# A change to a kernel

A Trainium2 kernel in raw Bass. Each change is traced through the code before it is run; then its result is given, and at the end why.

## The inputs

From the reference program:

~~~python
D_MODEL = 1024
BATCH = 1
SEQ = 256
DEPTH = 2
DEC_BATCH = 8
DEC_SEQ = 8
PAST_LEN = 1024
PAGE_SIZE = 128
N_EVEN = (DEPTH + 1) // 2
N_ODD = DEPTH // 2
H_A = 8
DK_A = 32
DV_A = 64
QK_A = H_A * 2 * DK_A
W_A = H_A * DV_A
A_COLS = 2 * QK_A + W_A
H_B = 8
N_B = 64
W_B = H_B * N_B
LORA_W = 64
LORA_A = 64
LORA_G = 128
B_COLS = 3 * W_B + LORA_W + LORA_A + LORA_G
IN_COLS_EVEN = A_COLS + B_COLS
MIX_EVEN = W_A + W_B
CHUNK = 128
G_C = 8
E_C = 2 * D_MODEL
CG = E_C // G_C
D_FF = 2816
N_EXPERTS = 8
TOP_K = 2
D_FF_E = 1408
Q_BLOCK = 128
RMS_EPS = 1e-6
LN_EPS = 1e-5
LNX_EPS = 64e-5
NEG_INF = -1e30
kernel_name = 'hybrid_diffattn_rwkv7_gmlp_moe_step'
~~~

The reference program's inputs, by name, type and shape:

~~~text
x_prompt: float32 [1, 256, 1024]
x_sample: float32 [8, 8, 1024]
cache_k: float32 [1, 80, 128, 8, 64]
cache_v: float32 [1, 80, 128, 8, 64]
state_wkv: float32 [1, 8, 8, 64, 64]
state_shift: float32 [1, 8, 1792]
page_table: int32 [8, 8]
c_prompt: float32 [1, 1024]
c_sample: float32 [8, 1024]
w_mod: float32 [2, 1024, 6144]
b_mod: float32 [2, 6144]
norm1_g: float32 [2, 1024]
norm2_g: float32 [2, 1024]
final_g: float32 [1024]
w_in_e: float32 [1, 1024, 3328]
w_out_e: float32 [1, 1024, 1024]
lam_q1: float32 [1, 32]
lam_k1: float32 [1, 32]
lam_q2: float32 [1, 32]
lam_k2: float32 [1, 32]
subln_g: float32 [1, 64]
mu_b: float32 [1, 1792]
w0: float32 [1, 512]
w_up: float32 [1, 64, 512]
a0: float32 [1, 512]
a_up: float32 [1, 64, 512]
g_up: float32 [1, 128, 512]
k_k: float32 [1, 512]
k_a: float32 [1, 512]
r_k: float32 [1, 8, 64]
lnx_g: float32 [1, 512]
lnx_b: float32 [1, 512]
w_in_o: float32 [1, 1024, 4096]
lnv_g: float32 [1, 2048]
lnv_b: float32 [1, 2048]
w_s: float32 [1, 8, 128, 128]
b_s: float32 [1, 8, 128]
w_out_o: float32 [1, 2048, 1024]
ffn_gate: float32 [1, 1024, 2816]
ffn_up: float32 [1, 1024, 2816]
ffn_down: float32 [1, 2816, 1024]
router_w: float32 [1, 1024, 8]
router_b: float32 [1, 8]
exp_gate: float32 [1, 8, 1024, 1408]
exp_up: float32 [1, 8, 1024, 1408]
exp_down: float32 [1, 8, 1408, 1024]
~~~

## The kernel

This version passes the check below. Parts that the changes do not touch are left out, as marked.

~~~python
import math
from contextlib import ExitStack
import concourse.bass as bass
import numpy as np
from concourse import mybir
F32 = mybir.dt.float32
F32R = mybir.dt.float32r
I32 = mybir.dt.int32
ALU = mybir.AluOpType
ACT = mybir.ActivationFunctionType
AX = mybir.AxisListType
ds = bass.ds
P = 128
# ... lines 14 to 29 left out
CAP = 128
# ... lines 31 to 78 left out
    def __init__(self, sem, names, base=0):
        self.sem, self.names, self.base = sem, names, base
# ... lines 81 to 95 left out
    f = np.arange(P)[None, :]
    c = {}
    c["ident"] = (p == f)
    c["block64"] = (p // 64 == f // 64)
    g = np.arange(RC)[None, :]
    r = p % RC
    c["ident32"] = (r == g)
    c["low16"] = (g < r) & (g // 16 == r // 16)
    c["up16"] = (r < g) & (g // 16 == r // 16)
    c["up16incl"] = (r <= g) & (g // 16 == r // 16)
    c["up32off"] = (r < g) & (g // 16 != r // 16)
    c["up32"] = (r < g)
    c["up32incl"] = (r <= g)
    c["evenodd"] = ((p // 16) % 2 == np.arange(2)[None, :])
    c["up"] = (p < f)
    c["upincl"] = (p <= f)
    c["upincl8"] = (p <= f) & (p // DS == f // DS)
    c["iota"] = f + 0 * p
    c["halfsum"] = (f[:, 0:32] == p // 64)
    c["halfcast"] = (f // 64 == p % 32)
    e = np.arange(64)[None, :]
    c["lower_e"] = (e % 8 < e // 8) & (p >= 0)
    c["slope"] = np.exp2(-8.0 * np.arange(1, H + 1) / H)[None, :] / SCALE + 0 * p
    c["rowmask"] = (p // 32 == np.arange(4)[None, :])
    c["map0"] = ((p // DS) % 2 == 0)
    c["map1"] = ((p // DS) % 2 == 1)
    c["token"] = p + P * np.arange(3)[None, :]
    c["valid"] = np.stack([np.ones(P), np.ones(P), np.arange(P) < TS], 1)
    hq = (p // 16) * DS + p % DS
    c["pairsum"] = (hq == np.arange(64)[None, :])
    c["sumheads"] = (p % DS == np.arange(DS)[None, :])
    return {k: np.ascontiguousarray(v.astype(np.float32)) for k, v in c.items()}
def attention_constants():
    q = np.arange(P)[:, None]
    k = np.arange(TP)[None, :]
    dist = np.stack([np.where(k <= q + P * b, k - (q + P * b), -1e30) for b in range(2)], 1)
    r = np.arange(P)
    head, qs = r // 16, r % DS
    slope = np.exp2(-8.0 * (head + 1) / H)[:, None]
    pos = np.arange(PAST + DS)[None, :]
    qp = (PAST + qs)[:, None]
    bias = np.where(pos <= qp, -slope * np.abs(qp - pos), -1e30)
    rows = np.arange(P) % 64
    own = (rows[:, None] // DS == np.arange(512)[None, :] // DV)
    return np.concatenate([dist.reshape(P, -1), bias, own], 1).astype(np.float32)
def scan_mask():
    t = np.arange(T)
    keep = np.where(t < TP, t % RC != 0, (t - TP) % DS != 0)
    return np.ascontiguousarray(np.broadcast_to(np.tile(keep, 4), (P, 4 * T)).astype(np.float32))
def build(nc, a, o):
    ctx = ExitStack()
    with ctx:
        program(nc, ctx, a, o)
def program(nc, ctx, a, o):
    def sb(name, shape, dt=F32):
        return ctx.enter_context(nc.sbuf_tensor(name, shape, dt))
    def sem(name):
        return ctx.enter_context(nc.semaphore(name))
    ring = sb("ring", [P, RING, SLOT])
    xT = sb("xT", [P, KT, T])
    hT = sb("hT", [P, KT, T])
    modT = sb("modT", [P, 2, 48, NC_])
    bmod = sb("bmod", [P, 2, 48])
    gains = sb("gains", [P, 5, KT])
    const_cols = const_columns()
    n_const = sum(v.shape[1] for v in const_cols.values())
    consts = sb("consts", [P, n_const])
    cst, at = {}, 0
    for name, v in const_cols.items():
        cst[name] = consts[:, at:at + v.shape[1]]
        at += v.shape[1]
    ones = sb("ones", [P, P])
    cT = sb("cT", [P, KT, 32])
    gsc = sb("gsc", [P, KT, NC_])
    rstd = sb("rstd", [P, T])
    ptab = sb("ptab", [1, NB * NPG], I32)
    small = sb("small", [P, 64])
    colsE = sb("colsE", [P, 74])
    modrow = sb("modrow", [P, 2 * P])
    gtmp = sb("gtmp", [P, TS])
    lamw = sb("lamw", [P, 4, DK])
    shift_out = sb("shift_out", [P, 14, NC_])
    rounds_i = sb("rounds_i", [P, 2], I32)
    row_at = sb("row_at", [P, 1], I32)
    n_arena = nc.sbuf_bytes_remaining // 4 - 8
    with nc.sbuf_tensor("arena", [P, n_arena], F32) as arena:
        pass
    def split_tensor(name, at, *shape):
        assert at + int(np.prod(shape)) <= n_arena
        with ExitStack() as place:
            if at:
                place.enter_context(nc.sbuf_tensor(f"below_{name}", [P, at], F32))
            return place.enter_context(nc.sbuf_tensor(name, [P, *shape], F32R))
    hid_hi, hid_lo = (split_tensor(n, x * FT * T, FT, T) for x, n in enumerate(("hid_hi", "hid_lo")))
    at_split = 2 * FT * T
    wsplit = split_tensor("wsplit", at_split, 4 * SLOT)
    at_um = at_split + 4 * KT * 256
    at_sgate = at_split + 4 * SLOT
    at_hx = at_um + 2 * EC + 392
    assert at_hx >= at_sgate + 2 * T
    hx_hi, hx_lo = (split_tensor(n, at_hx + x * KT * T, KT, T) for x, n in enumerate(("hx_hi", "hx_lo")))
    at_htmp = at_hx + 2 * KT * T
    gx_hi, gx_lo = (split_tensor(n, at_um + x * KT * T, KT, T) for x, n in enumerate(("gx_hi", "gx_lo")))
    at_lnv = at_um + 2 * KT * T
    um_hi = split_tensor("um_hi", at_lnv, EC // P, T)
    um_lo = split_tensor("um_lo", 0, EC // P, T)
    ps = ctx.enter_context(nc.psum_tensor("ps", [P, 8, 512], F32))
    class Area:
        def __init__(self, at=0):
            self.at = at
        def take(self, *shape):
            n = int(np.prod(shape))
            v = arena[:, self.at:self.at + n]
            self.at += n
            assert self.at <= n_arena, (self.at, n_arena)
            if len(shape) == 2:
                v = v.rearrange("p (a b) -> p a b", b=shape[1])
            elif len(shape) == 3:
                v = v.rearrange("p (a b c) -> p a b c", b=shape[1], c=shape[2])
            return v
    ident, block64 = cst["ident"], cst["block64"]
    mu, w0c, a0c, kkc, kac, rkc, lgc, lbc, sgc, lamv = (
        colsE[:, 0:14], colsE[:, 14:18], colsE[:, 18:22], colsE[:, 22:26], colsE[:, 26:30],
        colsE[:, 30:34], colsE[:, 34:38], colsE[:, 38:42], colsE[:, 42:43], colsE[:, 43:44])
    landed = [sem(f"weights_landed{s}") for s in range(RING)]
    chunk_done, chunk_read = sem("chunk_done"), sem("chunk_read")
    inputs_in, consts_in, cond_in = sem("inputs_in"), sem("consts_in"), sem("conditions_in")
    attn_consts_in = sem("attention_constants_in")
    stores = sem("stores")
    def slot(g0, k):
        return (g0 + k) % RING
    def use(g0, k, i):
        return i + (g0 + k) // RING
    def wait_weights(eng, g0, k, i):
        eng.wait_ge(landed[slot(g0, k)], 16 * (use(g0, k, i) + 1))
    def wait_psum(eng, g0, c):
        eng.wait_ge(chunk_read, c + (g0 + 1))
    def wait_done(eng, g0, c):
        eng.wait_ge(chunk_done, c + (g0 + 1 + DONE0))
    def pbank(g0, k):
        return 2 * ((g0 + k) % 2)
    def slot_view(g0, k, kt, n):
        return ring[:, slot(g0, k), 0:kt * n].rearrange("p (k n) -> p k n", n=n)
    hi_ready, lo_ready = sem("weights_hi"), sem("weights_lo")
    def parts(s0, k, kt, n, stride=SLOT):
        at = ((s0 + k) % 2) * stride
        return [wsplit[:, x + at:x + at + kt * n].rearrange("p (k n) -> p k n", n=n)
                for x in (0, 2 * stride)]
    def split_hi(eng, copy, g0, s0, c, k, i, kt, n, stride=SLOT):
        wait_weights(eng, g0, k, i)
        eng.wait_ge(chunk_done, c + (g0 - 1 + DONE0))
        copy(parts(s0, k, kt, n, stride)[0], slot_view(g0, k, kt, n)).then_inc(hi_ready, 1)
    def split_lo(eng, g0, s0, c, k, i, kt, n, stride=SLOT):
        eng.wait_ge(hi_ready, c + (s0 + 1))
        hi, lo = parts(s0, k, kt, n, stride)
        eng.tensor_tensor(lo, slot_view(g0, k, kt, n), hi.bitcast(F32), ALU.subtract
                          ).then_inc(lo_ready, 1)
    def split_both(dve, g0, s0, n_chunks, kt, n, stride=SLOT):
        def body(c, k, i):
            split_hi(dve, nc.vector.tensor_copy, g0, s0, c, k, i, kt, n, stride)
            split_lo(dve, g0, s0, c, k, i, kt, n, stride)
        by_four(dve, n_chunks, body)
    def act_copy(out, in_):
        return nc.scalar.activation(out, in_, ACT.Copy)
    def split_hi_all(act, g0, s0, n_chunks, kt, n, stride=SLOT):
        by_four(act, n_chunks, lambda c, k, i: split_hi(act, act_copy, g0, s0, c, k, i, kt, n, stride))
    def split_lo_all(pool, g0, s0, n_chunks, kt, n, stride=SLOT):
# ... lines 263 to 459 left out
    def residual_vector(dve, g0, n_chunks, tiles, gate_layer, gate, nm, before=None):
# ... lines 461 to 924 left out
        first = isinstance(i, int) and i == 0
# ... lines 926 to 1574 left out
        for cc in range(0 if part else 4):
# ... lines 1576 to 1896 left out
        dve.drain()
        for n in range(3):
            rows = P if n < 2 else TS
            nc.vector.bn_aggr(aggr[0:rows, n, 0:2], stats[0:rows, n, :, :])
        dve.drain()
        parts_ = ((slice(0, P), slice(0, 2)), (slice(0, TS), slice(2, 3)))
        for rows, n in parts_:
            last = nc.vector.tensor_scalar(aggr[rows, n, 1:2], aggr[rows, n, 1:2], LN_EPS, None,
                                           ALU.add)
        last.then_inc(lnv_var, 1)
        in_o_lo(dve, N_V + 1)
        dve.wait_ge(lnv_root, 1)
        for rows, n in parts_:
            nc.vector.reciprocal(aggr[rows, n, 1:2], aggr[rows, n, 1:2])
        dve.drain()
        for rows, n in parts_:
            last = nc.vector.scalar_tensor_tensor(aggr[rows, n, 2:3], aggr[rows, n, 0:1], -1.0,
                                                  aggr[rows, n, 1:2], ALU.mult, ALU.mult)
        last.then_inc(lnv_scale, 1)
        for half in range(2):
            cols = slice(half * (EC // 2), (half + 1) * (EC // 2))
            for n in range(2):
                dve.wait_ge(v_centred, 3 * half + n + 1)
                nc.vector.tensor_tensor(vtk[:, n, cols], vtk[:, n, cols], lnvg[:, cols], ALU.mult)
            in_o_lo(dve, N_V + 2 + half)
            dve.drain()
            for n in range(2):
                last = nc.vector.tensor_tensor(vtk[:, n, cols], vtk[:, n, cols], lnvb[:, cols],
                                               ALU.add)
            last.then_inc(v_ready, 1)
    def v_norm_sample(pool):
        for half in range(2):
            cols = slice(half * (EC // 2), (half + 1) * (EC // 2))
            v = vtk[0:TS, 2, cols]
            pool.wait_ge(v_centred, 3 * half + 3)
            nc.gpsimd.tensor_tensor(v, v, lnvg[0:TS, cols], ALU.mult)
            pool.drain()
            nc.gpsimd.tensor_tensor(v, v, lnvb[0:TS, cols], ALU.add).then_inc(v_ready_sample, 1)
    def gated_vector(dve, step):
        for m in GATED_IN[step]:
            dve.wait_ge(mixed_mm, m + 1)
            nc.vector.tensor_tensor(mtmp[:, m % 2, :], ps[:, 4 + m % 4, 0:T], bsB[:, m // 2, :],
                                    ALU.add).then_inc(mixed_rd, 1)
            dve.drain()
            dve.wait_ge(chunk_read, G_IN_O + N_V + m // 2 + 1 + READ0)
            nc.vector.tensor_tensor(uT[:, m, :], uT[:, m, :], mtmp[:, m % 2, :], ALU.mult
                                    ).then_inc(gated, 1)
        for m in GATED_IN[step]:
            dve.wait_ge(gated_hi, m + 1)
            nc.vector.tensor_tensor(um_lo[:, m, :], uT[:, m, :], um_hi[:, m, :].bitcast(F32),
                                    ALU.subtract).then_inc(gated_lo, 1)
    def mixed_vector(dve):
        for step in range(3, 8):
            if step < 7:
                in_o_lo(dve, N_V + step + 1)
            else:
                split_lo(dve, G_OUT_O, S_OUT_O, 0, 0, 0, *out_o_kn)
            gated_vector(dve, step)
        gated_vector(dve, 8)
        split_lo(dve, G_OUT_O, S_OUT_O, 1, 1, 0, *out_o_kn)
    gated, gated_hi, gated_lo = sem("gated"), sem("gated_hi"), sem("gated_lo")
    ESLOTS = 3
    wexp = split_tensor("wexp", 0, 2 * ESLOTS * SLOT)
    at_he = 2 * ESLOTS * SLOT
    he_hi, he_lo = (split_tensor(n, at_he + x * FE * CAP, FE, CAP)
                    for x, n in enumerate(("he_hi", "he_lo")))
    at_xg = at_he + 2 * FE * CAP
    xg_hi, xg_lo = (split_tensor(n, at_xg + x * KT * CAP, KT, CAP)
                    for x, n in enumerate(("xg_hi", "xg_lo")))
    at_ye = at_xg + 2 * KT * CAP
    ye_hi, ye_lo = (split_tensor(n, at_ye + x * D, D) for x, n in enumerate(("ye_hi", "ye_lo")))
    at_pt = at_ye + 2 * D
    PT = split_tensor("slots_to_tokens", at_pt, T)
    Psel = split_tensor("tokens_to_slots", at_pt + T, 3, CAP)
    aE = Area(at_pt + T + 3 * CAP)
    sel = aE.take(3, NE + 1)
    gate = aE.take(3, NE + 1)
    rank = aE.take(3, NE + 1)
    gslot = aE.take(1)
    at_hidden = aE.at
# ... lines 1977 to 1982 stand in the diff
    rw = aQ.take(KT, NE)
    rbB = aQ.take(NE)
    lgT = aQ.take(T)
    lg = aQ.take(3, NE)
    ex = aQ.take(3, NE)
    cmpA = aQ.take(3, 64)
    cmpB = aQ.take(3, 64)
    beaten = aQ.take(3, NE)
    tot = aQ.take(NE)
    r1 = aQ.take(3)
    r2 = aQ.take(3)
    rounds_f = aQ.take(2)
    assert aQ.at <= at_hidden + DFE
    router_in = sem("router_loads")
    h2_row, h2_stored = sem("token_rows_copied"), sem("token_rows_stored")
    rows_landed = sem("expert_rows_landed")
    rt_pe = Steps(sem("router_pe"), ["logits", "lgtok", "h2a", "h2b", "h2c", "rank", "total"])
    rt_act = Steps(sem("router_act"), ["lgT", "exp"])
    rt_dve = Steps(sem("router_dve"), ["max", "gate", "rounds"])
    EX0, EX_DVE, EX_ACT = 2, 3, 1
    ex_pe = Steps(sem("expert_pe"), ["scatterA", "scatterB", "turned", "rows", "rows_turned"], EX0)
    ex_dve = Steps(sem("expert_dve"), ["accA", "accB", "select", "rows", "xg_lo"], EX_DVE)
    ex_act = Steps(sem("expert_act"), ["PT", "xg_hi"], EX_ACT)
    silu_e, hid_e = sem("expert_silu"), sem("expert_hidden")
    turned_e = sem("hidden_turned")
    turned_hi, turned_lo = sem("hidden_turned_hi"), sem("hidden_turned_lo")
    ye_hi_done, ye_lo_done = sem("expert_out_hi"), sem("expert_out_lo")
    def router_loads(pool):
        pool.wait_ge(x_ready, 4)
        pool.dma_start(rw[:, :, :], a["router_w"]).then_inc(router_in, 16)
        pool.dma_start(rbB, a["router_b"].partition_broadcast(P)).then_inc(router_in, 16)
    def router_tensor(pe):
        pe.wait_ge(router_in, 32)
        nm = norms[3]
        for q in range(KT):
            pe.wait_ge(h_samp, 2 * nm.n + 1 + q // 4)
            pe.wait_ge(h_high_tile, KT * nm.n + q + 1)
            mm = nc.tensor.matmul(ps[0:NE, 0, 0:T], rw[:, q, :], hT[:, q, :], start=q == 0,
                                  stop=q == KT - 1)
        mm.then_inc(rt_pe.sem, 1)
        pe.wait_ge(rt_act.sem, rt_act.at("lgT"))
        for n in range(3):
            rows = P if n < 2 else TS
            mm = nc.tensor.transpose(ps[0:rows, 1, n * NE:n * NE + NE], lgT[0:NE, n * P:n * P + rows],
                                     ident[0:NE, 0:NE])
        mm.then_inc(rt_pe.sem, 1)
        for n, name in enumerate("abc"):
            rows = P if n < 2 else TS
            for q in range(KT):
                mm = nc.tensor.transpose(ps[0:rows, 2 + 2 * n + q // 4, (q % 4) * P:(q % 4) * P + P],
                                         hT[:, q, n * P:n * P + rows], ident)
            mm.then_inc(rt_pe.sem, 1)
        pe.wait_ge(rt_dve.sem, rt_dve.at("gate"))
        chosen = lambda a, b: sel[:, a:b, 0:NE]
        by_block = lambda a, b: ps[:, 0, a * NE:b * NE].rearrange("p (n e) -> p n e", e=NE)
        nc.tensor.matmul(by_block(0, 3), cst["up"], chosen(0, 3), start=True, stop=False)
        nc.tensor.matmul(by_block(1, 3), ones[:, :], chosen(0, 1).to_broadcast([P, 2, NE]), start=False,
                         stop=False)
        nc.tensor.matmul(by_block(2, 3), ones[:, :], chosen(1, 2), start=False, stop=True
                         ).then_inc(rt_pe.sem, 1)
        nc.tensor.matmul(ps[:, 1, 4 * NE:7 * NE].rearrange("p (n e) -> p n e", e=NE), ones[:, :], chosen(0, 3), start=True, stop=True
                         ).then_inc(rt_pe.sem, 1)
    def router_scalar(act):
        act.wait_ge(rt_pe.sem, rt_pe.at("logits"))
        nc.scalar.activation(lgT[0:NE, :], ps[0:NE, 0, 0:T], ACT.Copy).then_inc(rt_act.sem, 1)
        act.wait_ge(rt_dve.sem, rt_dve.at("max"))
        nc.scalar.activation(ex[:, :, :], ex[:, :, :], ACT.Exp).then_inc(rt_act.sem, 1)
        for n, name in enumerate("abc"):
            rows = P if n < 2 else TS
            act.wait_ge(rt_pe.sem, rt_pe.at("h2" + name))
            nc.scalar.activation(h2_rows[0:rows, n, :].rearrange("p (a b) -> p a b", a=2),
                                 ps[0:rows, 2 + 2 * n:4 + 2 * n, :], ACT.Copy
                                 ).then_inc(h2_row, 1)
    def token_rows_store(pool):
        for n in range(3):
            rows = P if n < 2 else TS
            pool.wait_ge(h2_row, n + 1)
# ... lines 2060 to 2065 stand in the diff
        token_rows_store(pool)
        pool.wait_ge(ex_dve.sem, 2)
        expert_rows(pool)
        def body(e, t):
            pool.wait_ge(ex_dve.sem, ex_dve.at("rows", t))
            expert_rows(pool)
        each_expert(pool, body)
    def router_vector(dve):
        dve.wait_ge(router_in, 32)
        nc.vector.memset(lg[:, :, :], 0.0)
        dve.drain()
        expert_lo(dve, 1, 0)
        dve.wait_ge(rt_pe.sem, rt_pe.at("lgtok"))
        b3 = rbB.unsqueeze(1)
        nc.vector.tensor_tensor(lg[:, 0:2, :], ps[:, 1, 0:2 * NE].rearrange("p (n e) -> p n e", e=NE),
                                b3.to_broadcast([P, 2, NE]), ALU.add)
        nc.vector.tensor_tensor(lg[0:TS, 2, :], ps[0:TS, 1, 2 * NE:3 * NE], rbB[0:TS, :], ALU.add)
        dve.drain()
        nc.vector.tensor_reduce(r1, lg[:, :, :], AX.X, ALU.max)
        dve.drain()
        nc.vector.tensor_tensor(ex[:, :, :], lg[:, :, :], r1.unsqueeze(2).to_broadcast([P, 3, NE]),
                                ALU.subtract).then_inc(rt_dve.sem, 1)
        full = [P, 3, NE, NE]
        mine = lg[:, :, :].unsqueeze(3).to_broadcast(full)
        other = lg[:, :, :].unsqueeze(2).to_broadcast(full)
        c4 = cmpA[:, :, :].rearrange("p n (e f) -> p n e f", f=NE)
        d4 = cmpB[:, :, :].rearrange("p n (e f) -> p n e f", f=NE)
        nc.vector.tensor_tensor(c4, other, mine, ALU.is_gt)
        nc.vector.tensor_tensor(d4, other, mine, ALU.is_equal)
        dve.drain()
        nc.vector.tensor_tensor(cmpB[:, :, :], cmpB[:, :, :],
                                cst["lower_e"].unsqueeze(1).to_broadcast([P, 3, 64]), ALU.mult)
        dve.drain()
        nc.vector.tensor_tensor(cmpA[:, :, :], cmpA[:, :, :], cmpB[:, :, :], ALU.add)
        dve.drain()
        nc.vector.tensor_reduce(beaten[:, :, :], c4, AX.X, ALU.add)
        dve.drain()
        nc.vector.tensor_scalar(sel[:, :, 0:NE], beaten[:, :, :], 1.5, None, ALU.is_lt)
        dve.drain()
        nc.vector.tensor_tensor(sel[:, :, 0:NE], sel[:, :, 0:NE],
                                cst["valid"].unsqueeze(2).to_broadcast([P, 3, NE]), ALU.mult)
        dve.wait_ge(rt_act.sem, rt_act.at("exp"))
        dve.drain()
        nc.vector.tensor_scalar(beaten[:, :, :], beaten[:, :, :], 1.5, None, ALU.is_lt)
        dve.drain()
        nc.vector.tensor_tensor(ex[:, :, :], ex[:, :, :], beaten[:, :, :], ALU.mult)
        dve.drain()
        nc.vector.tensor_reduce(r2, ex[:, :, :], AX.X, ALU.add)
        dve.drain()
        nc.vector.reciprocal(r2, r2)
        dve.drain()
        nc.vector.tensor_tensor(gate[:, :, 0:NE], ex[:, :, :], r2.unsqueeze(2).to_broadcast([P, 3, NE]),
                                ALU.mult).then_inc(rt_dve.sem, 1)
        dve.wait_ge(rt_pe.sem, rt_pe.at("rank"))
        nc.vector.tensor_copy(rank[:, :, 0:NE], ps[:, 0, 0:3 * NE].rearrange("p (n e) -> p n e", e=NE))
        dve.drain()
        select_vector(dve, 0)
        dve.wait_ge(rt_pe.sem, rt_pe.at("total"))
        nc.vector.tensor_reduce(beaten[:, 0, :], ps[:, 1, 4 * NE:7 * NE].rearrange("p (n e) -> p e n", e=NE),
                                AX.X, ALU.add)
        dve.drain()
        nc.vector.tensor_reduce(tot[:, 0:1], beaten[:, 0, :], AX.X, ALU.max)
        nc.vector.tensor_copy(sel[:, :, NE:NE + 1], sel[:, :, 0:1])
        nc.vector.tensor_copy(gate[:, :, NE:NE + 1], gate[:, :, 0:1])
        nc.vector.tensor_scalar(rank[:, :, NE:NE + 1], rank[:, :, 0:1], -float(CAP), None, ALU.add)
        dve.drain()
        nc.vector.tensor_scalar(rounds_f[:, 0:1], tot[:, 0:1], CAP + 0.5, 1.0, ALU.is_gt, ALU.add)
        nc.vector.tensor_scalar(rounds_f[:, 1:2], tot[:, 0:1], 2 * CAP + 0.5, None, ALU.is_gt)
        dve.drain()
        nc.vector.tensor_tensor(rounds_i[:, 0:1], rounds_f[:, 0:1], rounds_f[:, 1:2], ALU.add
                                ).then_inc(rt_dve.sem, 1)
        dve.wait_ge(ex_pe.sem, 1)
        rows_vector()
    def rounds(eng):
        eng.wait_ge(rt_dve.sem, rt_dve.at("rounds"))
        return eng.value_load(rounds_i[0:1, 0:1], min_val=1, max_val=3)
    def each_expert(eng, body, after_round=None):
        n = rounds(eng)
        with eng.Fori(0, n) as r:
            with eng.Fori(0, NE) as e:
                body(e, r * NE + e)
            if after_round is not None:
                after_round()
    S_BASE = [len([g for g in range(G_EXP) if g % RING == s]) for s in range(RING)]
    def expert_slot(j):
        return (G_EXP + j) % RING
    def expert_use(j, turn):
        s = expert_slot(j)
        per = len([q for q in range(N_EXP) if expert_slot(q) == s])
        before = len([q for q in range(j) if expert_slot(q) == s])
        return turn * per + (S_BASE[s] + before + 1)
    def expert_parts(j, kt, n):
        at = ((j + 1) % ESLOTS) * 2 * SLOT
        return [wexp[:, x + at:x + at + kt * n].rearrange("p (k n) -> p k n", n=n) for x in (0, SLOT)]
    def expert_flat(j):
        at = ((j + 1) % ESLOTS) * 2 * SLOT
        return [wexp[:, x + at:x + at + SLOT] for x in (0, SLOT)]
    def expert_hi(act, j, t):
        act.wait_ge(landed[expert_slot(j)], 16 * expert_use(j, t))
        if j >= 2:
            act.wait_ge(chunk_done, N_EXP * t + (G_EXP + j - ESLOTS + 1 + DONE0))
        elif j == 1:
            act.wait_ge(chunk_done, G_EXP + DONE0)
        act_copy(expert_flat(j)[0], ring[:, expert_slot(j), :]).then_inc(hi_ready, 1)
    lo_exp = sem("expert_weights_lo")
    def expert_lo(eng, j, t):
        eng.wait_ge(hi_ready, N_EXP * t + (S_EXP + j + 1))
        hi, lo = expert_flat(j)
        eng.tensor_tensor(lo, ring[:, expert_slot(j), :], hi.bitcast(F32), ALU.subtract
                          ).then_inc(lo_exp, 1)
    psT = ps[:, 4:6, :].rearrange("p b n -> p (b n)")
    TURNS = ((0, 1), (2, 3, 4), (5, 6, 7), (8, 9, 10))
    def turned_at(g):
        return (g[0] % 8) * P, (g[0] % 8 + len(g)) * P
    def first_experts_low(dve):
        def before(m):
            if m == KT - 1:
                expert_lo(dve, 0, 0)
        return before
    def experts_zero(pool):
        pool.wait_ge(x_ready, 4)
        nc.gpsimd.memset(ye_hi[:, :].bitcast(F32), 0.0)
        nc.gpsimd.memset(ye_lo[:, :].bitcast(F32), 0.0)
# ... lines 2189 to 2194 stand in the diff
            rows = P if n < 2 else TS
            mm = nc.tensor.matmul(ps[:, 7, 8:9], Psel[0:rows, n, :].bitcast(F32), cst["token"][0:rows, n:n + 1],
                                  start=n == 0, stop=n == 2)
        mm.then_inc(ex_pe.sem, 1)
    def turn_rows():
        for q in range(KT):
            mm = nc.tensor.transpose(ps[:, 6 + q // 4, (q % 4) * CAP:(q % 4) * CAP + CAP],
                                     rows_in[:, q * P:q * P + P], ident)
        mm.then_inc(ex_pe.sem, 1)
    def scatter_tensor(hf, done, bank=4):
        for q in range(4):
            m = 4 * hf + q
            nc.tensor.matmul(ps[:, bank + q, 0:T], ye_hi[:, m * P:m * P + P], PT[:, :], start=True,
                             stop=False)
            mm = nc.tensor.matmul(ps[:, bank + q, 0:T], ye_lo[:, m * P:m * P + P], PT[:, :],
                                  start=False, stop=True)
        mm.then_inc(done, 1)
    def turn_hidden(g):
        for x in g:
            c = (x % 8) * P
            mm = nc.tensor.transpose(psT[:, c:c + P], hidden[:, x * P:x * P + P], ident)
        mm.then_inc(turned_e, 1)
    def expert_tensor(pe):
        pe.wait_ge(ex_dve.sem, 1)
        pe.wait_ge(h2_row, 3)
        expert_row_ids()
        pe.wait_ge(ex_dve.sem, 2)
        pe.wait_ge(rows_landed, 16)
        turn_rows()
        def chunk(j, t):
            pe.wait_ge(lo_exp, N_EXP * t + (j + 1))
        def body(e, t):
            pe.wait_ge(ex_act.sem, 2 * t + EX_ACT)
            pe.wait_ge(ex_dve.sem, 5 * t + EX_DVE)
            for j in range(N_EG):
                chunk(j, t)
                pe.wait_ge(hid_e, 4 * t + (j // 2 + 1))
                if j < 4:
                    pe.wait_ge(ye_hi_done, 4 * t + (j + 1))
                    pe.wait_ge(ye_lo_done, 4 * t + (j + 1))
                hi, lo = expert_parts(j, KT, FCOL)
                out = ps[:, j % 4, 0:FCOL]
                for q in range(KT):
                    nc.tensor.matmul(out, xg_hi[:, q, :], hi[:, q, :], start=q == 0, stop=False)
                    nc.tensor.matmul(out, xg_hi[:, q, :], lo[:, q, :], start=False, stop=False)
                    mm = nc.tensor.matmul(out, xg_lo[:, q, :], hi[:, q, :], start=False,
                                          stop=q == KT - 1)
                mm.then_inc(chunk_done, 1)
                if j == 0:
                    scatter_tensor(0, ex_pe.sem)
                if j == 1:
                    pe.wait_ge(ex_dve.sem, ex_dve.at("accA", t))
                    scatter_tensor(1, ex_pe.sem)
                if j == 2:
                    pe.wait_ge(ex_dve.sem, ex_dve.at("accB", t))
                    for n in range(3):
                        rows = P if n < 2 else TS
                        nc.tensor.transpose(ps[:, 6, n * P:n * P + rows],
                                            Psel[0:rows, n, :].bitcast(F32), ident[0:rows, 0:rows])
                    for n in range(3):
                        rows = P if n < 2 else TS
                        mm = nc.tensor.matmul(ps[:, 7, 0:1], Psel[0:rows, n, :].bitcast(F32),
                                              gate[0:rows, n, ds(e, 1)], start=n == 0, stop=n == 2)
                    mm.then_inc(ex_pe.sem, 1)
                if j == 3:
                    pe.wait_ge(hid_e, 4 * t + (0 + 1 + 2))
                    turn_hidden(TURNS[0])
                if j == 4:
                    pe.wait_ge(ex_act.sem, ex_act.at("PT", t))
                    pe.wait_ge(ex_dve.sem, ex_dve.at("select", t))
                    expert_row_ids()
                if j == 5:
                    pe.wait_ge(hid_e, 4 * t + (1 + 1 + 2))
                    pe.wait_ge(turned_lo, 4 * t + 1)
                    turn_hidden(TURNS[1])
            pe.wait_ge(hid_e, 4 * t + (2 + 1 + 2))
            pe.wait_ge(turned_lo, 4 * t + 2)
            turn_hidden(TURNS[2])
            pe.wait_ge(hid_e, 4 * t + (3 + 1 + 2))
            turn_hidden(TURNS[3])
            for j in range(N_EG, N_EXP):
                m = j - N_EG
                chunk(j, t)
                hi, lo = expert_parts(j, FE, 256)
                out = ps[:, m, 0:256]
                for q in range(FE):
                    if m == 0 and q in (5, 8):
                        pe.wait_ge(turned_lo, 4 * t + (3 if q == 5 else 4))
                    mm = three_passes(out, (he_hi[:, q, :], he_lo[:, q, :]),
                                      (hi[:, q, :], lo[:, q, :]), q == 0, q == FE - 1)
                mm.then_inc(chunk_done, 1)
                if m == 0:
                    pe.wait_ge(ex_dve.sem, ex_dve.at("rows", t))
                    pe.wait_ge(rows_landed, 16 * t + 32)
                    turn_rows()
        each_expert(pe, body)
        pe.wait_ge(ye_zero, 1)
        pe.wait_ge(last_ye, 2)
        pe.wait_ge(ex_act.sem, EX_ACT)
        scatter_tensor(0, last_pe)
        scatter_tensor(1, last_pe, 0)
    ye_zero, last_ye, last_pe = sem("ye_zero"), sem("last_ye"), sem("last_scatter")
    def tokens_hi_scalar():
        nc.scalar.activation(xg_hi[:, :, :].rearrange("p (a k) c -> p a (k c)", a=2),
                             ps[:, 6:8, :], ACT.Copy).then_inc(ex_act.sem, 1)
    def turned_scalar(act, n, t):
        act.wait_ge(turned_e, 4 * t + (n + 1))
        g = TURNS[n]
        lo, up = turned_at(g)
        nc.scalar.activation(he_hi[:, g[0]:g[-1] + 1, :].rearrange("p a c -> p (a c)"),
                             psT[:, lo:up], ACT.Copy).then_inc(turned_hi, 1)
    def expert_out_scalar(act, m, t):
        act.wait_ge(chunk_done, N_EXP * t + (G_EXP + N_EG + m + 1 + DONE0))
        nc.scalar.activation(ye_hi[:, m * 256:m * 256 + 256], ps[:, m, 0:256], ACT.Identity,
                             scale=gslot).then_inc(ye_hi_done, 1)
    def expert_scalar(act):
        act.drain().then_inc(ye_hi_done, 4)
        act.wait_ge(ye_zero, 1)
        act.wait_ge(rt_dve.sem, rt_dve.at("rounds"))
        act.wait_ge(ex_pe.sem, 2)
        tokens_hi_scalar()
        def body(e, t):
            expert_hi(act, 2, t)
            for j in range(N_EG):
                if j % 2 == 0:
                    act.wait_ge(chunk_done, N_EXP * t + (G_EXP + j + 1 + DONE0))
                    c = (j // 2) * FCOL
                    nc.scalar.activation(hidden[:, c:c + FCOL], ps[:, j % 4, 0:FCOL], ACT.Silu
                                         ).then_inc(silu_e, 1)
                if j == 7:
                    break
                expert_hi(act, j + 3, t)
                if j == 2:
                    act.wait_ge(ex_pe.sem, ex_pe.at("turned", t))
                    nc.scalar.activation(gslot, ps[:, 7, 0:1], ACT.Copy)
                    nc.scalar.activation(PT[:, :], ps[:, 6, 0:T], ACT.Copy).then_inc(ex_act.sem, 1)
                if j == 3:
                    turned_scalar(act, 0, t)
                if j == 5:
                    turned_scalar(act, 1, t)
            turned_scalar(act, 2, t)
            turned_scalar(act, 3, t)
            expert_hi(act, 10, t)
            expert_out_scalar(act, 0, t)
            expert_hi(act, 11, t)
            act.wait_ge(ex_pe.sem, ex_pe.at("rows_turned", t))
            tokens_hi_scalar()
            expert_out_scalar(act, 1, t)
            expert_hi(act, 12, t)
            expert_out_scalar(act, 2, t)
            expert_hi(act, 13, t)
            expert_out_scalar(act, 3, t)
        each_expert(act, body)
        act.drain().then_inc(last_ye, 1)
    def select_vector(dve, e):
        for n in range(3):
            last = nc.vector.tensor_scalar(Psel[:, n, :], cst["iota"], rank[:, n, ds(e, 1)],
# ... lines 2352 to 2358 stand in the diff
    def tokens_lo_vector(dve, at):
        dve.wait_ge(ex_act.sem, at)
        nc.vector.tensor_tensor(xg_lo[:, :, :].rearrange("p (a k) c -> p a (k c)", a=2),
                                ps[:, 6:8, :],
                                xg_hi[:, :, :].bitcast(F32).rearrange("p (a k) c -> p a (k c)", a=2),
                                ALU.subtract).then_inc(ex_dve.sem, 1)
    def turned_vector(dve, n, t):
        dve.wait_ge(turned_hi, 4 * t + (n + 1))
        g = TURNS[n]
        lo, up = turned_at(g)
        flat = "p a c -> p (a c)"
        nc.vector.tensor_tensor(he_lo[:, g[0]:g[-1] + 1, :].rearrange(flat), psT[:, lo:up],
                                he_hi[:, g[0]:g[-1] + 1, :].bitcast(F32).rearrange(flat),
                                ALU.subtract).then_inc(turned_lo, 1)
    def hidden_vector(dve, n, t):
        dve.wait_ge(silu_e, 4 * t + (n + 1))
        dve.wait_ge(chunk_done, N_EXP * t + (G_EXP + 2 * n + 1 + 1 + DONE0))
        h = hidden[:, n * FCOL:n * FCOL + FCOL]
        nc.vector.tensor_tensor(h, h, ps[:, 2 * (n % 2) + 1, 0:FCOL], ALU.mult).then_inc(hid_e, 1)
    def expert_out_vector(dve, m, t):
        dve.wait_ge(ye_hi_done, 4 * t + (m + 1 + 4))
        cols = slice(m * 256, m * 256 + 256)
        nc.vector.scalar_tensor_tensor(ye_lo[:, cols], ps[:, m, 0:256], gslot,
                                       ye_hi[:, cols].bitcast(F32), ALU.mult, ALU.subtract
                                       ).then_inc(ye_lo_done, 1)
    def expert_vector(dve):
        dve.drain().then_inc(hid_e, 2)
        dve.drain().then_inc(ye_lo_done, 4)
        tokens_lo_vector(dve, EX_ACT)
        dve.wait_ge(ye_zero, 1)
        def body(e, t):
            expert_lo(dve, 2, t)
            for j in range(N_EG):
                if j % 2:
                    hidden_vector(dve, j // 2, t)
                if j < 2:
                    dve.wait_ge(ex_pe.sem, ex_pe.at("scatterA" if j == 0 else "scatterB", t))
                    accumulate_vector(j).then_inc(ex_dve.sem, 1)
                if j == 2:
                    dve.wait_ge(ex_pe.sem, ex_pe.at("turned", t))
                    select_vector(dve, e + 1)
                if j == 5:
                    dve.wait_ge(ex_pe.sem, ex_pe.at("rows", t))
                    rows_vector()
                if j == 7:
                    break
                expert_lo(dve, j + 3, t)
                if j == 3:
                    turned_vector(dve, 0, t)
                if j == 5:
                    turned_vector(dve, 1, t)
            turned_vector(dve, 2, t)
            turned_vector(dve, 3, t)
            expert_lo(dve, 10, t)
            expert_out_vector(dve, 0, t)
            expert_lo(dve, 11, t)
            tokens_lo_vector(dve, ex_act.at("xg_hi", t))
            expert_out_vector(dve, 1, t)
            expert_lo(dve, 12, t)
            expert_out_vector(dve, 2, t)
            expert_out_vector(dve, 3, t)
            expert_lo(dve, 13, t)
        def after_round():
            dve.drain()
            nc.vector.tensor_scalar(rank[:, :, :], rank[:, :, :], -float(CAP), None, ALU.add)
            dve.drain()
        each_expert(dve, body, after_round)
        dve.drain().then_inc(last_ye, 1)
        for half in range(2):
            k4 = slice(4 * half, 4 * half + 4)
            dve.wait_ge(last_pe, half + 1)
            accumulate_vector(half, 0 if half else 4)
            dve.drain()
            accs = acc[:, k4, TP:T].rearrange("p k (b s) -> p k b s", s=DS)
            g = modT[:, 1, G2 + 4 * half:G2 + 4 * half + 4, 1:NC_]
            nc.vector.tensor_tensor(accs, accs, g.unsqueeze(3).to_broadcast([P, 4, NB, DS]), ALU.mult)
            dve.drain()
            nc.vector.tensor_tensor(xT[:, k4, TP:T], xT[:, k4, TP:T], acc[:, k4, TP:T], ALU.add)
            for m in range(4 * half, 4 * half + 4):
                nc.vector.scalar_tensor_tensor(xT[:, m, 0:TP], acc[:, m, 0:TP],
# ... lines 2439 to 2752 left out
~~~

## The check

Each version is built for the chip and then run in the instruction-level simulator with its race detector on. The run must end, and the outputs must be finite and agree with the reference within bounds. A version can fail by a data race, a semaphore race, a deadlock, NaN or inf, wrong values, a read of memory that it has not written, or a refusal by the build. The simulator fills memory that was never written with NaN and refuses most reads of bytes that still belong to an earlier tile.

## Change 1, to the kernel above

~~~diff
--- before.py
+++ after.py
@@ -1977,6 +1977,7 @@
     hidden = aE.take(DFE)
     h2_rows = aE.take(3, D)
     rows_in = aE.take(D)
+    row_id, zero_id = aE.take(1), aE.take(1)
     h2_store = nc.dram_tensor("token_rows", [T, D], F32).ap()
     acc = hT
     aQ = Area(at_hidden)
@@ -2060,6 +2061,8 @@
             pool.dma_start(h2_store[n * P:n * P + rows, :], h2_rows[0:rows, n, :]).then_inc(h2_stored, 16)
         pool.wait_ge(h2_stored, 48)
     def expert_rows(pool):
+        nc.gpsimd.tensor_tensor(row_at[:, 0:1], row_id, zero_id, ALU.add)
+        pool.drain()
         nc.gpsimd.indirect_dma_start(rows_in, None, h2_store, bass.IndirectOffsetOnAxis(ap=row_at[:, 0:1], axis=0)
                                      ).then_inc(rows_landed, 16)
     def expert_pool(pool):
@@ -2189,6 +2192,7 @@
         nc.gpsimd.memset(PT[:, :].bitcast(F32), 0.0)
         pool.wait_ge(rt_pe.sem, rt_pe.at("h2c"))
         nc.gpsimd.memset(acc[:, :, :], 0.0)
+        nc.gpsimd.memset(zero_id, 0.0)
         pool.drain().then_inc(ye_zero, 1)
     def expert_row_ids():
         for n in range(3):
@@ -2352,7 +2356,7 @@
                                            sel[:, n, ds(e, 1)], ALU.is_equal, ALU.mult)
         last.then_inc(ex_dve.sem, 1)
     def rows_vector():
-        nc.vector.tensor_copy(row_at[:, 0:1], ps[:, 7, 8:9]).then_inc(ex_dve.sem, 1)
+        nc.vector.tensor_copy(row_id, ps[:, 7, 8:9]).then_inc(ex_dve.sem, 1)
     def accumulate_vector(hf, bank=4):
         return nc.vector.tensor_tensor(acc[:, 4 * hf:4 * hf + 4, :], acc[:, 4 * hf:4 * hf + 4, :],
                                        ps[:, bank:bank + 4, 0:T], ALU.add)
~~~

### Trace

1. The diff, in order.
 - Hunk 1: `row_id, zero_id = aE.take(1), aE.take(1)` after `rows_in`, two fp32 `[P,1]` columns of the arena.
 - Hunk 2: `expert_rows` gains a Pool add `row_id + zero_id` into `row_at` (int32 `[P,1]`), then `pool.drain()`, before the indirect DMA.
 - Hunk 3: `experts_zero` gains a Pool memset of `zero_id` before the drain that raises `ye_zero`.
 - Hunk 4: `rows_vector` writes `row_id` instead of `row_at`, from PSUM bank 7 column 8, with the same `ex_dve` increment.

2. Place. `aE` grows by 8 bytes per partition. T = 320, KT = 8, FE = 11, and a SLOT of 2816 (8 x 352 or 11 x 256) puts `at_pt` at 23808. The Psel end is 24512, `hidden` starts at 24594, `h2_rows` at 26002 and `rows_in` at 29074, so the new columns are 30098 and 30099. `um_hi` starts at 14080 + 8192 + 5120 = 27392 and ends at 32512, and its assert already demands an arena that long. The space therefore holds.

3. Do the columns alias live bytes? They lie inside the ranges of `um_hi` and `hx_lo`. The memset follows `pool.wait_ge(rt_pe.sem, rt_pe.at("h2c"))`, by which PE has passed its gMLP matmuls and the router transposes. The DVE write of `row_id` follows `dve.wait_ge(ex_pe.sem, 1)`, later still. `aQ` is bounded by `at_hidden + DFE`. The printed lines show no other owner; loads issued in left-out lines cannot be checked.

4. Is `zero_id` written before its first read? The call of `experts_zero` is left out, but its place follows from other lines. DVE executes `dve.wait_ge(ye_zero, 1)` before its expert body, and only that body raises the `rows` step that Pool awaits inside `expert_pool`. An `experts_zero` call after `expert_pool` on the Pool queue would already hang. Its body uses `nc.gpsimd`, and the `expert_pool` body is visible without it, so the memset and its drain precede `expert_pool`.

5. Is `row_id` written before its read? `select_vector(dve, 0)` brings `ex_dve` to 1 and `rows_vector()` to 2; Pool waits for 2 before the first `expert_rows`. In turns, `accA`, `accB`, `select`, `rows` follow base 3, so turn 0's `rows` is 3 + 4 = 7, and a middle turn t gives 5t + 7. Pool waits on `ex_dve.at("rows", t)`. The count of increments is unchanged, since the copy kept its `then_inc`. The matmul output spans all 128 partitions (CAP = 128), so no lane stays NaN.

6. Can the Pool add overwrite `row_at` while the previous gather still reads it? The gather before the loop raises `rows_landed` to 16; PE waits for 16, and in turn 0 at j = 4 runs `expert_row_ids`. DVE waits on that step, runs `rows_vector`, and Pool waits on DVE. For turn 1, PE passed `16 * 0 + 32` at m == 0 of turn 0 before its next ids. In the last turn the same chain holds. Every earlier gather has landed before the new add.

7. Can DVE overwrite `row_id` before Pool reads it? The add is drained before the gather is issued, and the gather's completion is what PE awaits before the ids of the next turn. The write after read is closed by the same chain.

8. Pool write to Pool gather. The descriptor cores read partitions that other cores wrote, a hazard that the Trainium skill's GPSIMD Engine Reference warns of for consecutive Pool instructions. Here `pool.drain()` stands between them, and the skill's page PSUM — Partial Sum Buffer states that a drain waits for the engine to go fully idle. The add has landed before the DMA is issued.

9. Legality. The add has two fp32 SBUF inputs and an int32 SBUF output, all `[P,1]`, 4-byte aligned; Pool touches no PSUM. DVE still does the PSUM read, now with an fp32 output. Token ids lie in 0 to 319, exact in fp32; adding 0.0 and converting on the write of an int32 output gives the same integer as the earlier conversion. Empty slots give 0, still a valid row.

10. Weighing. No fault was found. The riskiest new access is the gather's read of `row_at` after the Pool add, closed by `pool.drain()`; next is the reuse of `row_at`, closed by the wait for `rows_landed`. The left-out users of the arena leave a small doubt. The forecast is a pass.

Verdict before the run: it passes the check (chance of passing: 88 in 100).

### Result

The version was refused by the build.

~~~text
AssertionError: tensor_tensor on nc.gpsimd: an integer add needs in0, in1 and out of one dtype, got dt.float32, dt.float32 and dt.int32 (neuron-cc: NCC_EBIR028 "Integer TensorTensor operation add requires matching dtypes for all operands"); convert first, or use nc.vector.tensor_tensor
  line 2516, in program: @block.gpsimd
  line 2547, in _: expert_pool(pool)
  line 2071, in expert_pool: expert_rows(pool)
  line 2064, in expert_rows: nc.gpsimd.tensor_tensor(row_at[:, 0:1], row_id, zero_id, ALU.add)
~~~

## Trying a fix

The message refuses the new Pool add because an integer `tensor_tensor` add needs `in0`, `in1` and `out` of one dtype. `row_id` and `zero_id` come from `aE.take(1)`, so both are fp32, while `row_at` is declared `I32`. The mixed dtypes of hunk 2 set this off, in the first call of `expert_rows` from `expert_pool`, before any instruction runs. The repair can give the add three int32 operands, with the conversion done earlier. The DVE copy in `rows_vector` already converted fp32 to int32 before the change, so it can do so again into an int32 view of `row_id`. An fp32 zero and an int32 zero have the same bits, so `zero_id` needs only an int32 view at the add. The other printed Pool adds have fp32 operands throughout.

~~~diff
--- before.py
+++ after.py
@@ -1978,5 +1978,5 @@
     h2_rows = aE.take(3, D)
     rows_in = aE.take(D)
-    row_id, zero_id = aE.take(1), aE.take(1)
+    row_id, zero_id = aE.take(1).bitcast(I32), aE.take(1)
     h2_store = nc.dram_tensor("token_rows", [T, D], F32).ap()
     acc = hT
@@ -2062,5 +2062,5 @@
         pool.wait_ge(h2_stored, 48)
     def expert_rows(pool):
-        nc.gpsimd.tensor_tensor(row_at[:, 0:1], row_id, zero_id, ALU.add)
+        nc.gpsimd.tensor_tensor(row_at[:, 0:1], row_id, zero_id.bitcast(I32), ALU.add)
         pool.drain()
         nc.gpsimd.indirect_dma_start(rows_in, None, h2_store, bass.IndirectOffsetOnAxis(ap=row_at[:, 0:1], axis=0)
~~~

All three operands of the Pool add become int32, which meets the named condition, and ids from 0 to 319 plus zero stay exact. The DVE copy converts from PSUM as it did in the passing kernel. The addresses, the arena total and the semaphore counts do not move. The remaining risks are the `bitcast` of an arena slice to `I32` and a race on the two new columns with a left-out user of that space; both look small. Chance of passing: 87 in 100.

The patched version passed the check.

The run confirms that int32 views of `row_id` and `zero_id` cure the fault for the check; the patched version was not run on a chip. The Pool add, its drain and the memset stay, and no order is added. The conversion to int32 goes back from the Pool add to the DVE copy; the rest of the change is kept. "The other printed Pool adds have fp32 operands throughout" went too far: the one such add, in `v_norm_sample`, reads `vtk` and `lnvb`, whose declarations are left out, so it guessed at them.

## Why change 1 failed

The rule that decides the case comes from the build's message: an integer add on `nc.gpsimd` takes both inputs and the output in one dtype. An int32 output alone is enough to bring the add under it. The Trainium skill's GPSIMD Engine Reference describes the matching case, an exact wrapping add on one 32-bit integer dtype. Before the change no Pool add stood here: the DVE copy out of PSUM in `rows_vector` wrote `row_at` and converted on the way.

On a chip. The build refuses this version, so no program exists and nothing reaches a chip.

The trace in hindsight. Step 9 went wrong. It wrote down the exact dtypes, "two fp32 SBUF inputs and an int32 SBUF output", and then passed them because "adding 0.0 and converting on the write of an int32 output gives the same integer". That showed the value would be right if the instruction existed; it assumed without a check that a Pool add may take fp32 inputs and write an integer output. The printed declarations of `row_at` and `arena` marked this as the operand set to doubt.

Step 10 repeated the miss: it weighed two orderings and the left-out users of the arena, and not the dtypes. Step 3 placed the columns inside the ranges of `um_hi` and `hx_lo`, which is right: `at_hx` is 22272 + 4096 + 392 = 26760, so `hx_lo` spans 29320 to 31880, and `um_hi` spans 27392 to 32512. The patched version keeps both columns there and passes. The ordering steps 4 to 8 do not bear on the refusal.

To carry over. When a change adds a `tensor_tensor` add on `nc.gpsimd` with an int32 output, compare the declared dtypes of in0, in1 and out: by the message all three must be one dtype, however exact the values are. Here float32 inputs with an int32 output were refused.
